# FFN gate and up products: a seven-product 2×2 block scheme over the first four k tiles, with operand sums formed by accumulating DMA and activation buffers split over shared slots

A Trainium2 kernel in Tile, reviewed for correctness before it was run.

## The reference

~~~python
import jax, jax.numpy as jnp
from jax import lax
import numpy as np
D_MODEL = 2048
BATCH = 1
SEQ = 256
DEPTH = 1
BRANCH_W = D_MODEL // 2
N_BRANCH = 3
EPS = 1e-6
CONV_W = 4
LRU_BLOCKS = 16
LRU_BLOCK = BRANCH_W // LRU_BLOCKS
LRU_C = 8.0
GDN_HEADS = 8
GDN_HEAD_DIM = BRANCH_W // GDN_HEADS
GDN_CHUNK = 64
RWKV_HEAD = 64
RWKV_HEADS = BRANCH_W // RWKV_HEAD
RWKV_W_RANK = 64
RWKV_A_RANK = 64
RWKV_G_RANK = 160
RWKV_GN_EPS = 64e-5
RWKV_COLS = 3 * BRANCH_W + RWKV_W_RANK + RWKV_A_RANK + RWKV_G_RANK
D_FF = ((8 * D_MODEL // 3 + 255) // 256) * 256
IN_SIZES = (BRANCH_W, BRANCH_W,
            3 * BRANCH_W, BRANCH_W, GDN_HEADS, GDN_HEADS,
            RWKV_COLS,
            N_BRANCH * D_MODEL)
N_IN = sum(IN_SIZES)
kernel_name = 'hybrid_rglru_gdn_rwkv7_block'
def split_cols(t, sizes):
    idx = [int(i) for i in np.cumsum(sizes)[:-1]]
    return jnp.split(t, idx, axis=-1)
def rms_norm(x, w):
    xf = x.astype(jnp.float32)
    y = xf * lax.rsqrt(jnp.mean(xf * xf, axis=-1, keepdims=True) + EPS)
    return (y * w.astype(jnp.float32)).astype(x.dtype)
def l2_normalize(t):
    return t * lax.rsqrt(jnp.sum(t * t, axis=-1, keepdims=True) + EPS)
def causal_depthwise_conv(x, w, b=None):
    k = w.shape[0]
    xp = jnp.pad(x, ((0, 0), (k - 1, 0), (0, 0)))
    y = lax.conv_general_dilated(xp, w[:, None, :].astype(x.dtype), window_strides=(1,), padding='VALID',
                                 dimension_numbers=('NWC', 'WIO', 'NWC'), feature_group_count=x.shape[-1])
    return y if b is None else y + b.astype(x.dtype)
def rglru_branch(x_in, gate_in, conv_w, conv_b, w_a, b_a, w_x, b_x, lam):
    dtype = x_in.dtype
    xc = causal_depthwise_conv(x_in, conv_w, conv_b).astype(jnp.float32)
    B, S, C = xc.shape
    xb = xc.reshape(B, S, LRU_BLOCKS, LRU_BLOCK)
    r = jax.nn.sigmoid(jnp.einsum('bsgi,gij->bsgj', xb, w_a.astype(jnp.float32)).reshape(B, S, C) + b_a)
    i = jax.nn.sigmoid(jnp.einsum('bsgi,gij->bsgj', xb, w_x.astype(jnp.float32)).reshape(B, S, C) + b_x)
    log_a = -LRU_C * r * jax.nn.softplus(-lam.astype(jnp.float32))
    a = jnp.exp(log_a)
    u = jnp.sqrt(-jnp.expm1(2.0 * log_a)) * (i * xc)
    def combine(left, right):
        a_l, b_l = left
        a_r, b_r = right
        return a_l * a_r, a_r * b_l + b_r
    _, h = lax.associative_scan(combine, (a, u), axis=1)
    return (jax.nn.gelu(gate_in.astype(jnp.float32)) * h).astype(dtype)
def chunk_gated_delta_rule(q, k, v, g, beta):
    B, S, H, Dk = q.shape
    Dv = v.shape[-1]
    C = GDN_CHUNK
    N = S // C
    def to_chunks(t):
        return jnp.moveaxis(t.reshape(B, N, C, H, -1), 3, 1)
    q, k, v = to_chunks(q), to_chunks(k), to_chunks(v)
    g = to_chunks(g[..., None])[..., 0]
    beta = to_chunks(beta[..., None])[..., 0]
    gc = jnp.cumsum(g, axis=-1)
    causal = jnp.tril(jnp.ones((C, C), bool))
    strict = jnp.tril(jnp.ones((C, C), bool), -1)
    decay = jnp.exp(jnp.where(causal, gc[..., :, None] - gc[..., None, :], -jnp.inf))
    kk = jnp.einsum('bhnid,bhnjd->bhnij', k, k)
    m = jnp.where(strict, beta[..., :, None] * kk * decay, 0.0)
    a_mat = m + jnp.eye(C, dtype=m.dtype)
    rhs = jnp.concatenate([beta[..., None] * v, (beta * jnp.exp(gc))[..., None] * k], axis=-1)
    sol = lax.linalg.triangular_solve(a_mat, rhs, left_side=True, lower=True, unit_diagonal=True)
    u_v, w_k = sol[..., :Dv], sol[..., Dv:]
    attn = jnp.where(causal, jnp.einsum('bhnid,bhnjd->bhnij', q, k) * decay, 0.0)
    q_dec = q * jnp.exp(gc)[..., None]
    k_dec = k * jnp.exp(gc[..., -1:] - gc)[..., None]
    g_last = jnp.exp(gc[..., -1])
    xs = tuple(jnp.moveaxis(t, 2, 0) for t in (u_v, w_k, attn, q_dec, k_dec, g_last))
    def step(state, inp):
        u_v_c, w_k_c, attn_c, q_c, k_c, gl = inp
        u = u_v_c - jnp.einsum('bhck,bhkv->bhcv', w_k_c, state)
        o = jnp.einsum('bhck,bhkv->bhcv', q_c, state) + jnp.einsum('bhij,bhjv->bhiv', attn_c, u)
        state = state * gl[..., None, None] + jnp.einsum('bhck,bhcv->bhkv', k_c, u)
        return state, o
    s0 = jnp.zeros((B, H, Dk, Dv), q.dtype)
    _, o = lax.scan(step, s0, xs)
    return jnp.transpose(o, (1, 0, 3, 2, 4)).reshape(B, S, H, Dv)
def gated_deltanet_branch(qkv, z, beta_raw, alpha_raw, conv_w, a_log, dt_bias, norm_w):
    dtype = qkv.dtype
    B, S, _ = qkv.shape
    qkv = jax.nn.silu(causal_depthwise_conv(qkv, conv_w).astype(jnp.float32))
    q, k, v = (t.reshape(B, S, GDN_HEADS, GDN_HEAD_DIM) for t in jnp.split(qkv, 3, axis=-1))
    q = l2_normalize(q) * (GDN_HEAD_DIM ** -0.5)
    k = l2_normalize(k)
    beta = jax.nn.sigmoid(beta_raw.astype(jnp.float32))
    g = -jnp.exp(a_log.astype(jnp.float32)) * jax.nn.softplus(alpha_raw.astype(jnp.float32) + dt_bias.astype(jnp.float32))
    o = chunk_gated_delta_rule(q, k, v, g, beta)
    o = o * lax.rsqrt(jnp.mean(o * o, axis=-1, keepdims=True) + EPS) * norm_w.astype(jnp.float32)
    o = o * jax.nn.silu(z.astype(jnp.float32)).reshape(B, S, GDN_HEADS, GDN_HEAD_DIM)
    return o.reshape(B, S, BRANCH_W).astype(dtype)
def rwkv7_branch(slab, mu, w0, w_up, a0, a_up, g_up, k_k, k_a, r_k, ln_w, ln_b):
    dtype = slab.dtype
    f32 = jnp.float32
    s = slab.astype(f32)
    prev = jnp.pad(s, ((0, 0), (1, 0), (0, 0)))[:, :-1]
    s = s + (prev - s) * mu.astype(f32)
    r, k, v, w_lo, a_lo, g_lo = split_cols(s, (BRANCH_W, BRANCH_W, BRANCH_W, RWKV_W_RANK, RWKV_A_RANK, RWKV_G_RANK))
    B, S, _ = r.shape
    w = -jax.nn.softplus(-(w0.astype(f32) + jnp.tanh(w_lo) @ w_up.astype(f32))) - 0.5
    a = jax.nn.sigmoid(a0.astype(f32) + a_lo @ a_up.astype(f32))
    g = jax.nn.sigmoid(g_lo) @ g_up.astype(f32)
    def heads(t):
        return t.reshape(B, S, RWKV_HEADS, RWKV_HEAD)
    kk = l2_normalize(heads(k * k_k.astype(f32)))
    k = k * (1.0 + (a - 1.0) * k_a.astype(f32))
    r_h, k_h, v_h, a_h = heads(r), heads(k), heads(v), heads(a)
    dec = heads(jnp.exp(-jnp.exp(w)))
    xs = tuple(jnp.moveaxis(t, 1, 0) for t in (r_h, dec, k_h, v_h, kk, a_h))
    def step(state, inp):
        r_t, d_t, k_t, v_t, kk_t, a_t = inp
        sa = jnp.einsum('bhvk,bhk->bhv', state, -kk_t)
        state = (state * d_t[:, :, None, :] + sa[..., None] * (kk_t * a_t)[:, :, None, :]
                 + v_t[..., None] * k_t[:, :, None, :])
        return state, jnp.einsum('bhvk,bhk->bhv', state, r_t)
    s0 = jnp.zeros((B, RWKV_HEADS, RWKV_HEAD, RWKV_HEAD), f32)
    _, out = lax.scan(step, s0, xs)
    out = jnp.moveaxis(out, 0, 1)
    mean = jnp.mean(out, axis=-1, keepdims=True)
    var = jnp.mean(jnp.square(out - mean), axis=-1, keepdims=True)
    out = ((out - mean) * lax.rsqrt(var + RWKV_GN_EPS)).reshape(B, S, BRANCH_W) * ln_w.astype(f32) + ln_b.astype(f32)
    bonus = jnp.sum(r_h * k_h * r_k.astype(f32), axis=-1, keepdims=True) * v_h
    return ((out + bonus.reshape(B, S, BRANCH_W)) * g).astype(dtype)
def hybrid_mixer(h, w_in, lru_conv_w, lru_conv_b, lru_w_a, lru_b_a, lru_w_x, lru_b_x, lru_lambda,
                 gdn_conv_w, gdn_a_log, gdn_dt_bias, gdn_norm_w,
                 rwkv_mu, rwkv_w0, rwkv_w_up, rwkv_a0, rwkv_a_up, rwkv_g_up, rwkv_k_k, rwkv_k_a, rwkv_r_k,
                 rwkv_ln_w, rwkv_ln_b, w_branch, w_out):
    B, S, D = h.shape
    p = h @ w_in
    lru_x, lru_g, qkv, z, beta_raw, alpha_raw, rw, gate_raw = split_cols(p, IN_SIZES)
    y_a = rglru_branch(lru_x, lru_g, lru_conv_w, lru_conv_b, lru_w_a, lru_b_a, lru_w_x, lru_b_x, lru_lambda)
    y_b = gated_deltanet_branch(qkv, z, beta_raw, alpha_raw, gdn_conv_w, gdn_a_log, gdn_dt_bias, gdn_norm_w)
    y_c = rwkv7_branch(rw, rwkv_mu, rwkv_w0, rwkv_w_up, rwkv_a0, rwkv_a_up, rwkv_g_up, rwkv_k_k, rwkv_k_a,
                       rwkv_r_k, rwkv_ln_w, rwkv_ln_b)
    gates = jax.nn.sigmoid(gate_raw.astype(jnp.float32)).astype(h.dtype).reshape(B, S, N_BRANCH, D)
    mixed = (gates[:, :, 0] * (y_a @ w_branch[0]) + gates[:, :, 1] * (y_b @ w_branch[1])
             + gates[:, :, 2] * (y_c @ w_branch[2]))
    return mixed @ w_out
def swiglu(h, w_gate, w_up, w_down):
    return (jax.nn.silu(h @ w_gate) * (h @ w_up)) @ w_down
def setup_inputs(seed: int = 0) -> dict:
    key = jax.random.key(seed)
    ks = iter(jax.random.split(key, 48))
    f32 = jnp.float32
    L, D, BW = DEPTH, D_MODEL, BRANCH_W
    def normal(shape, scale):
        return jax.random.normal(next(ks), shape, f32) * scale
    def unif(shape, lo, hi):
        return jax.random.uniform(next(ks), shape, f32, lo, hi)
    def gain(shape):
        return 1.0 + normal(shape, 0.02)
    u = unif((L, BW), 0.9, 0.999)
    a_base = u ** (1.0 / LRU_C)
    lru_lambda = jnp.log(a_base) - jnp.log1p(-a_base)
    dt = jnp.exp(unif((L, GDN_HEADS), float(np.log(1e-3)), float(np.log(1e-1))))
    gdn_dt_bias = dt + jnp.log(-jnp.expm1(-dt))
    return {
        'x': jax.random.normal(next(ks), (BATCH, SEQ, D), f32),
        'norm_mix_pre': gain((L, D)),
        'norm_mix_post': gain((L, D)),
        'norm_ffn_pre': gain((L, D)),
        'norm_ffn_post': gain((L, D)),
        'w_in': normal((L, D, N_IN), D ** -0.5),
        'lru_conv_w': normal((L, CONV_W, BW), CONV_W ** -0.5),
        'lru_conv_b': normal((L, BW), 0.02),
        'lru_w_a': normal((L, LRU_BLOCKS, LRU_BLOCK, LRU_BLOCK), LRU_BLOCK ** -0.5),
        'lru_b_a': normal((L, BW), 0.02),
        'lru_w_x': normal((L, LRU_BLOCKS, LRU_BLOCK, LRU_BLOCK), LRU_BLOCK ** -0.5),
        'lru_b_x': normal((L, BW), 0.02),
        'lru_lambda': lru_lambda,
        'gdn_conv_w': normal((L, CONV_W, 3 * BW), CONV_W ** -0.5),
        'gdn_a_log': jnp.log(unif((L, GDN_HEADS), 1.0, 16.0)),
        'gdn_dt_bias': gdn_dt_bias,
        'gdn_norm_w': gain((L, GDN_HEAD_DIM)),
        'rwkv_mu': unif((L, RWKV_COLS), 0.0, 1.0),
        'rwkv_w0': unif((L, BW), -6.0, -1.0),
        'rwkv_w_up': normal((L, RWKV_W_RANK, BW), 0.05),
        'rwkv_a0': normal((L, BW), 0.1),
        'rwkv_a_up': normal((L, RWKV_A_RANK, BW), 0.05),
        'rwkv_g_up': normal((L, RWKV_G_RANK, BW), RWKV_G_RANK ** -0.5),
        'rwkv_k_k': 0.85 + normal((L, BW), 0.02),
        'rwkv_k_a': gain((L, BW)),
        'rwkv_r_k': normal((L, RWKV_HEADS, RWKV_HEAD), 0.1),
        'rwkv_ln_w': gain((L, BW)),
        'rwkv_ln_b': normal((L, BW), 0.02),
        'w_branch': normal((L, N_BRANCH, BW, D), BW ** -0.5),
        'w_out': normal((L, D, D), D ** -0.5),
        'ffn_w_gate': normal((L, D, D_FF), D ** -0.5),
        'ffn_w_up': normal((L, D, D_FF), D ** -0.5),
        'ffn_w_down': normal((L, D_FF, D), D_FF ** -0.5),
    }
def reference(x, norm_mix_pre, norm_mix_post, norm_ffn_pre, norm_ffn_post, w_in,
              lru_conv_w, lru_conv_b, lru_w_a, lru_b_a, lru_w_x, lru_b_x, lru_lambda,
              gdn_conv_w, gdn_a_log, gdn_dt_bias, gdn_norm_w,
              rwkv_mu, rwkv_w0, rwkv_w_up, rwkv_a0, rwkv_a_up, rwkv_g_up, rwkv_k_k, rwkv_k_a, rwkv_r_k,
              rwkv_ln_w, rwkv_ln_b, w_branch, w_out, ffn_w_gate, ffn_w_up, ffn_w_down):
    for l in range(DEPTH):
        h = rms_norm(x, norm_mix_pre[l])
        h = hybrid_mixer(h, w_in[l], lru_conv_w[l], lru_conv_b[l], lru_w_a[l], lru_b_a[l], lru_w_x[l], lru_b_x[l],
                         lru_lambda[l], gdn_conv_w[l], gdn_a_log[l], gdn_dt_bias[l], gdn_norm_w[l],
                         rwkv_mu[l], rwkv_w0[l], rwkv_w_up[l], rwkv_a0[l], rwkv_a_up[l], rwkv_g_up[l], rwkv_k_k[l],
                         rwkv_k_a[l], rwkv_r_k[l], rwkv_ln_w[l], rwkv_ln_b[l], w_branch[l], w_out[l])
        x = x + rms_norm(h, norm_mix_post[l])
        h = rms_norm(x, norm_ffn_pre[l])
        h = swiglu(h, ffn_w_gate[l], ffn_w_up[l], ffn_w_down[l])
        x = x + rms_norm(h, norm_ffn_post[l])
    return x
_first_inputs = setup_inputs
def setup_inputs(seed=0):
    import zlib
    import numpy as np
    out = dict(_first_inputs(seed))
    spreads = {}
    factors = {'norm_mix_post': 3.465,
     'norm_ffn_pre': 3.314,
     'norm_ffn_post': 4.814,
     'lru_b_a': 8.0,
     'lru_b_x': 8.0,
     'gdn_norm_w': 5.013,
     'rwkv_w_up': 5.862,
     'rwkv_k_k': 7.904,
     'rwkv_k_a': 5.296,
     'rwkv_ln_w': 5.534,
     'rwkv_ln_b': 6.52}
    for name, (base, spread) in spreads.items():
        noise = np.random.default_rng([zlib.crc32(name.encode()), seed]).standard_normal(out[name].shape)
        drawn = base * np.exp(spread * noise) if base else spread * noise
        out[name] = __import__('jax').numpy.asarray(drawn.astype(out[name].dtype))
    for name, factor in factors.items():
        out[name] = (out[name] * factor).astype(out[name].dtype)
    return out
_narrow_inputs = setup_inputs
def setup_inputs(seed=0):
    out = dict(_narrow_inputs(seed))
    wider = {'norm_ffn_post': 3.92,
     'lru_conv_b': 4.33,
     'lru_b_a': 12.0,
     'lru_b_x': 10.29,
     'gdn_norm_w': 3.56,
     'rwkv_k_k': 5.91,
     'rwkv_ln_w': 3.55,
     'rwkv_ln_b': 3.55}
    for name, times in wider.items():
        mean = out[name].mean()
        out[name] = (mean + times * (out[name] - mean)).astype(out[name].dtype)
    return out
_drawn_inputs = setup_inputs
def setup_inputs(seed=0):
    import zlib
    import numpy as np
    out = dict(_drawn_inputs(seed))
    spreads = {}
    factors = {}
    for name, (base, spread) in spreads.items():
        noise = np.random.default_rng([zlib.crc32(name.encode()), seed]).standard_normal(out[name].shape)
        drawn = base * np.exp(spread * noise) if base else spread * noise
        out[name] = __import__('jax').numpy.asarray(drawn.astype(out[name].dtype))
    for name, factor in factors.items():
        out[name] = (out[name] * factor).astype(out[name].dtype)
    return out
~~~

## The kernel before

This version passed the check below.

Parts that the change does not touch are left out, as marked.

~~~python
import contextlib
import numpy as np
import concourse.bass as bass
import concourse.tile as tile
from concourse import mybir
F32 = mybir.dt.float32
F32R = mybir.dt.float32r
AF = mybir.ActivationFunctionType
ALU = mybir.AluOpType
AX = mybir.AxisListType
P = 128
T = 256
D = 2048
KD = D // P
BW = 1024
FF = 5632
KF = FF // P
EPS = 1e-6
GN_EPS = 64e-5
FIRST = 1 << 20
LATE = 6
AHEAD = 10
FILL = (0, 2, 2, 1)
EXPM05 = float(np.exp(-0.5))
OFF_LX, OFF_LG, OFF_Q, OFF_K, OFF_V, OFF_Z = 0, 1024, 2048, 3072, 4096, 5120
OFF_BETA, OFF_ALPHA, OFF_R, OFF_RK, OFF_RV, OFF_LO, OFF_GATE = 6144, 6152, 6160, 7184, 8208, 9232, 9520
BLK_LX, BLK_LG, BLK_Q, BLK_K, BLK_V, BLK_Z, BLK_R, BLK_RK, BLK_RV = 0, 4, 8, 12, 16, 20, 24, 28, 32
class Cols:
    def __init__(self):
        self.at, self.n = {}, 0
    def add(self, name, n):
        self.at[name] = self.n
        self.n += n
PAR = Cols()
for _n, _w in (("n1", 16), ("n3", 16), ("lcw", 32), ("lcb", 8), ("lba", 8), ("lbx", 8), ("lam", 8), ("gcw", 96),
               ("gnw", 1), ("muk", 8), ("mur", 8), ("muv", 8), ("mulo", 3), ("w0", 8), ("a0", 8), ("kk", 8),
               ("ka", 8), ("rk", 8), ("lnw", 8), ("lnb", 8), ("alog", 1), ("dtb", 1)):
    PAR.add(_n, _w)
CST = Cols()
for _n, _w in (("id", 128), ("rmask", 256), ("gmask", 128), ("bones", 128), ("rid64", 64), ("d16", 16), ("blk16", 32),
               ("low16", 32), ("top64", 1), ("half0", 1), ("half1", 1)):
    CST.add(_n, _w)
def constants():
    c = np.zeros((P, CST.n), np.float32)
    p = np.arange(P)[:, None]
    j = np.arange(P)[None, :]
    q, i = p % 64, np.arange(64)[None, :]
    def put(name, a):
        c[:, CST.at[name]:CST.at[name] + a.shape[1]] = a
    put("id", p == j)
    put("rmask", np.concatenate([i >= q, i > q, i > q, i >= q], 1))
    put("gmask", j >= p)
    put("bones", p // 64 == j // 64)
    put("rid64", q == i)
    put("d16", p % 16 == np.arange(16)[None, :])
    r, i = p % 32, np.arange(32)[None, :]
    put("blk16", r // 16 == i // 16)
    put("low16", (r >= 16) & (i < 16))
    put("half0", q < 32)
    put("half1", q >= 32)
    put("top64", p < 64)
    return c
def lay_out(inp):
    f = {k: np.asarray(v) for k, v in inp.items()}
# ... lines 65 to 85 left out
                      ("rk", "rwkv_r_k"), ("lnw", "rwkv_ln_w"), ("lnb", "rwkv_ln_b")):
        put(name, cm(f[key][0].reshape(-1)))
    par[64:72, PAR.at["alog"]] = f["gdn_a_log"][0]
    par[64:72, PAR.at["dtb"]] = f["gdn_dt_bias"][0]
    w = f["w_in"][0]
    lo = np.zeros((D, 384), np.float32)
    lo[:, 0:288] = w[:, OFF_LO:OFF_GATE]
    lo[:, 288:296] = w[:, OFF_BETA:OFF_BETA + 8]
    lo[:, 320:328] = w[:, OFF_ALPHA:OFF_ALPHA + 8]
    def blocks(w, width):
        g = min(2048 // width, w.shape[0] // P)
        return w.reshape(-1, g, P, w.shape[1] // width, width).transpose(3, 0, 2, 1, 4)
    w_in = np.concatenate([w[:, :OFF_BETA], w[:, OFF_R:OFF_LO]], 1)
    lru = np.zeros((P, 8, 2, P), np.float32)
    for g, key in enumerate(("lru_w_a", "lru_w_x")):
        b = f[key][0].reshape(8, 2, 64, 64)
        for h in range(2):
            lru[h * 64:(h + 1) * 64, :, g, h * 64:(h + 1) * 64] = b[:, h].transpose(1, 0, 2)
    up = np.zeros((P, 3, BW), np.float32)
    up[:64, 0] = f["rwkv_w_up"][0]
    up[64:, 0] = f["rwkv_a_up"][0]
    up[:, 1] = f["rwkv_g_up"][0, :128]
    up[:32, 2] = f["rwkv_g_up"][0, 128:]
    return {
        "x": f["x"][0], "xt": f["x"][0].T.reshape(4, 4, P, T).transpose(0, 2, 1, 3), "par": par, "cst": constants(), "w_lo": blocks(lo[:, :256], 256), "w_lo2": blocks(lo[:, 256:], 128), "lru": lru, "up": up,
        "n2": f["norm_mix_post"], "n4": f["norm_ffn_post"], "w_in": blocks(w_in, 256), "w_mix": blocks(w[:, OFF_GATE:], 512),
        "w_branch": np.stack([blocks(f["w_branch"][0, i], 512) for i in range(3)]),
        "w_out": blocks(f["w_out"][0], 512), "w_gate": blocks(f["ffn_w_gate"][0], 512),
        "w_up": blocks(f["ffn_w_up"][0], 512), "w_down": blocks(f["ffn_w_down"][0], 512),
    }
class Builder:
    def __init__(self, tc):
        self.tc, self.nc = tc, tc.nc
        self.cp = []
        self.feeds, self.load, self.hold = [], None, None
        self.n = 0
        self.mixers = True
    def pool(self, name, bufs=1, space=None):
        kw = {} if space is None else {"space": space}
        m = self.tc.tile_pool(name=name, bufs=bufs, **kw)
        p = m.__enter__()
        self.cp.append(m)
        return p
    def drop(self):
        self.cp.pop().__exit__(None, None, None)
    def uid(self, s):
        self.n += 1
        return f"{s}_{self.n}"
    def consts(self, cp, par, cst):
        nc = self.nc
        self.par_t = cp.tile([P, PAR.n], F32, name="par_t")
        self.cst_t = cp.tile([P, CST.n], F32, name="cst_t")
        nc.scalar.dma_start(self.par_t, par)
        self.rest = lambda: nc.scalar.dma_start(self.cst_t, cst)
        self.ones = cp.tile([P, 1], F32, name="ones")
        nc.gpsimd.memset(self.ones, 1.0)
        self.mhalf = cp.tile([P, 1], F32, name="mhalf")
        nc.scalar.mul(self.mhalf, self.ones, -0.5)
        self.rst128 = cp.tile([P, 256], F32, name="rst128")
        nc.gpsimd.memset(self.rst128, 1.0)
        nc.gpsimd.memset(self.rst128.rearrange("p (a b) -> p a b", b=128)[:, :, 0:1], 0.0)
        self.rst64 = cp.tile([P, 512], F32, name="rst64")
        nc.gpsimd.memset(self.rst64, 1.0)
        nc.gpsimd.memset(self.rst64.rearrange("p (a b) -> p a b", b=64)[:, :, 0:1], 0.0)
    def par(self, name, i=0, n=1):
        o = PAR.at[name] + i
        return self.par_t[:, o:o + n]
    def cst(self, name, i=0, n=128):
        o = CST.at[name] + i
        return self.cst_t[:, o:o + n]
    def weights(self, wp, src, kts, width):
        nc, tc = self.nc, self.tc
        g = 2048 // width
        for k0 in range(0, kts, g):
            gk = min(g, kts - k0)
            raw = wp.tile([P, 2048], F32, name=self.uid("raw"), tag="raw", bufs=self.raw_bufs)
            ahead = FIRST if self.feeds else self.ahead
            rv = raw[:, :gk * width].rearrange("p (k c) -> p k c", c=width)
            n = gk // 2 if self.feeds else gk
            for i in range(0, gk, n):
                with tc.high_priority(ahead):
                    with tc.issue_after(self.load) if self.feeds and self.load else contextlib.nullcontext():
                        self.load = nc.sync.dma_start(rv[:, i:i + n], src[k0 // g][:, i:i + n]).ins
                    if self.feeds:
                        self.feeds.pop(0)()
            hg = 1024 // width
            for h0 in range(0, gk, hg):
                hk = min(hg, gk - h0)
                wh = wp.tile([P, 1024], F32R, name=self.uid("wh"), tag="wh", bufs=self.h_bufs)
                wl = wp.tile([P, 1024], F32R, name=self.uid("wl"), tag="wl", bufs=self.h_bufs)
                n = hk * width
                s = raw[:, h0 * width:h0 * width + n]
                with tc.high_priority(ahead):
                    nc.scalar.copy(wh[:, :n], s)
                with tc.high_priority(ahead), tc.issue_after(self.hold) if self.hold else contextlib.nullcontext():
                    nc.vector.tensor_tensor(wl[:, :n], s, wh[:, :n].bitcast(F32), ALU.subtract)
                hv = wh.rearrange("p (k c) -> p k c", c=width)
                lv = wl.rearrange("p (k c) -> p k c", c=width)
                for k in range(hk):
                    yield k0 + h0 + k, hv[:, k], lv[:, k]
    def warm_up(self, pp, n):
        ps = pp.tile([P, P], F32, name="warm", tag="mm", bufs=self.mm_bufs)
        for _ in range(n):
            self.nc.tensor.matmul(ps, self.rst128[:, 0:P], self.rst128[:, 0:P], start=True, stop=True)
    def block_b(self, wp, pp, src, xh, xl, kts, sink, width=256):
        for _ in self.block_b_steps(wp, pp, src, xh, xl, kts, sink, width):
            pass
    def block_b_steps(self, wp, pp, src, xh, xl, kts, sink, width=256):
        nc = self.nc
        ps = pp.tile([P, 2, 256], F32, name=self.uid("mm"), tag="mm", bufs=self.mm_bufs)
        nct = width // P
        for k, h, l in self.weights(wp, src, kts, width):
            for c in range(nct):
                hs, ls = h[:, c * P:(c + 1) * P], l[:, c * P:(c + 1) * P]
                o = ps[:, c]
                nc.tensor.matmul(o, hs, xh[:, k], start=(k == 0 and c == 0), stop=False, skip_group_check=True)
                nc.tensor.matmul(o, hs, xl[:, k], start=False, stop=False, skip_group_check=True)
                nc.tensor.matmul(o, ls, xh[:, k], start=False, stop=(k == kts - 1), skip_group_check=True)
            yield k
        with self.tc.high_priority(self.ahead_evac):
            sink(ps[:, :nct])
    def block_a(self, wp, pp, src, xh, xl, kts, sink, last=False):
        for _ in self.block_a_steps(wp, pp, src, xh, xl, kts, sink, last):
            pass
    def block_a_steps(self, wp, pp, src, xh, xl, kts, sink, last=False):
        nc = self.nc
        self.turn = 1 - getattr(self, "turn", 0)
        tag, n = ("mm", self.mm_bufs) if self.turn or self.mixers else ("ptg", self.ps_bufs["ptg"])
        ps = [pp.tile([P, 512], F32, name=self.uid("mm"), tag=tag, bufs=n) for _ in range(2)]
        kept = []
        def products(t, k, h, l):
            ts = slice(t * P, (t + 1) * P)
            nc.tensor.matmul(ps[t], xh[:, k, ts], h, start=(k == 0), stop=False)
            nc.tensor.matmul(ps[t], xh[:, k, ts], l, start=False, stop=False)
            return nc.tensor.matmul(ps[t], xl[:, k, ts], h, start=False, stop=(k == kts - 1))
        for k, h, l in self.weights(wp, src, kts, 512):
            mm = products(0, k, h, l)
            kept.append((k, h, l))
            if not last or k < kts - LATE:
                for a in kept:
                    products(1, *a)
                kept = []
            yield k
        with self.tc.issue_after(mm.ins):
            for a in kept:
                products(1, *a)
        with self.tc.high_priority(self.ahead_evac):
            sink(ps)
    def split_channels(self, pp, src, dh, dl, k0, t):
        nc = self.nc
        ps = pp.tile([P, 4, P], F32, name=self.uid("tp"), tag="ptr", bufs=self.ps_bufs["ptr"])
        for k in range(4):
            nc.tensor.transpose(ps[:, k], src[:, k * P:(k + 1) * P], self.cst("id"))
        o = slice(t * P, (t + 1) * P)
        nc.scalar.copy(dh[:, k0:k0 + 4, o], ps)
        nc.vector.tensor_tensor(dl[:, k0:k0 + 4, o], ps, dh[:, k0:k0 + 4, o].bitcast(F32), ALU.subtract)
    def rstd(self, pool, ssq, n, scale, eps, width=None):
        nc = self.nc
        width = width or n
        r = pool.tile([P, width], F32, name=self.uid("rstd"), tag=f"rstd{width}{self.tmp_tag}", bufs=2)[:, 0:n]
        nc.vector.tensor_scalar(r, ssq, scale, eps, ALU.mult, ALU.add)
        nc.gpsimd.tensor_tensor(r, r, self.mhalf.to_broadcast([P, n]), ALU.pow)
        return r
    def to_channels(self, pp, group, w, dh, dl):
        nc = self.nc
        for k0 in range(0, KD, 4):
            for t in range(2):
                src = group(t, k0)
                ps = pp.tile([P, 4, P], F32, name=self.uid("tp"), tag="ptr", bufs=self.ps_bufs["ptr"])
                for k in range(4):
                    nc.tensor.transpose(ps[:, k], src[:, k * P:(k + 1) * P], self.cst("id"))
                o = slice(t * P, (t + 1) * P)
                for k in range(4):
                    last = nc.scalar.activation(dh[:, k0 + k, o], ps[:, k], AF.Identity, scale=self.par(w, k0 + k))
                for k in range(4):
                    res = nc.vector.scalar_tensor_tensor(dl[:, k0 + k, o], ps[:, k], self.par(w, k0 + k),
                                                   dh[:, k0 + k, o].bitcast(F32), ALU.mult, ALU.subtract)
                self.hold = self.hold or (res.ins if t else None)
        return last.ins
    def tmp(self, s="tmp"):
        return self.mp.tile([P, 512], F32, name=self.uid(s), tag=self.tmp_tag, bufs=self.tmp_bufs[self.tmp_tag])
    def u4(self, s="u4"):
        return self.up.tile([P, 1024], F32, name=self.uid(s), tag="u4", bufs=self.u4_bufs)
    def u8(self, s="u8"):
        return self.up.tile([P, 2048], F32, name=self.uid(s), tag="u8", bufs=2)
    def psum(self, s="px"):
        tag = "ptr" if self.tmp_tag == "tr" else "ptg"
        return self.pp.tile([P, 512], F32, name=self.uid(s), tag=tag, bufs=self.ps_bufs[tag])
    def slab(self, lead, n=2):
        tag = f"slab{lead}"
        t = self.mp.tile([P, n, 256 + lead], F32, name=self.uid(tag), tag=tag, bufs=self.slab_bufs)
        if lead:
            self.nc.gpsimd.memset(t[:, :, 0:lead], 0.0)
        return t
    def scaled(self, out, ps):
        self.nc.vector.tensor_tensor(out, ps, self.rbc.unsqueeze(1).to_broadcast([P, ps.shape[1], T]), ALU.mult)
    def put_dram(self, func):
        nc = self.nc
        d = self.dp.tile([P, 512], F32, name=self.uid("keep"))
        def sink(ps):
            t = self.sp.tile([P, 512], F32, name=self.uid("stage"), tag="stage", bufs=self.stage_bufs)
            self.scaled(t.rearrange("p (c t) -> p c t", c=2), ps)
            if func != AF.Copy:
                nc.scalar.activation(t, t, func)
            nc.scalar.dma_start(d, t)
        return sink, d
    def get(self, d, s):
        t = self.tmp(s)
        self.nc.sync.dma_start(t, d)
        return t
    def token_shift(self, out, s, mu, n):
        nc = self.nc
        nc.vector.tensor_tensor(out, s[:, :, 0:256], s[:, :, 1:257], ALU.subtract)
        for c in range(n):
            nc.vector.scalar_tensor_tensor(out[:, c], out[:, c], mu(c), s[:, c, 1:257], ALU.mult, ALU.add)
    def solve16(self, C, xc, rows):
# ... lines 302 to 304 left out
        for j in range(15):
# ... lines 306 to 308 left out
            nc.vector.tensor_tensor(t, t, xc[:, :, j:j + 1].to_broadcast([P, nu, m]), ALU.mult)
            nc.vector.tensor_tensor(xc[:, :, j + 1:16], xc[:, :, j + 1:16], t, ALU.subtract)
    def inverse64(self, C, diag, block, transposed):
        nc, nu = self.nc, C.shape[1]
        n = nu * 32
        for i in range(4):
            for h in range(2):
                s = diag(i, h)
                c = C[32 * i:32 * i + 32]
                c = c.rearrange("p (u n) t -> p u n t", n=s.shape[2]) if len(s.shape) == 4 else c
                half = self.cst("blk16", 16 * h, 1)[32 * i:32 * i + 32]
                if h:
                    nc.vector.scalar_tensor_tensor(c, s, half, c, ALU.mult, ALU.add)
                else:
                    nc.scalar.activation(c, s, AF.Copy, scale=half)
        xc = yield
        v32 = lambda t: t.rearrange("p (u t) -> p u t", t=32)
        bc = lambda m: m.unsqueeze(1).to_broadcast([P, nu, 32])
        quad = [slice(32 * i, 32 * i + 32) for i in range(4)]
        c0, c1 = slice(0, 32), slice(32, 64)
        D, DT, W, W1 = (v32(self.tmp(x)[:, 0:n]) for x in ("D", "DT", "W", "W1"))
        nc.vector.tensor_tensor(D.rearrange("p u (d t) -> p u d t", d=2), xc.unsqueeze(2).to_broadcast([P, nu, 2, 16]),
# ... lines 331 to 341 left out
        for u in range(nu):
            for i in range(4):
                nc.tensor.matmul(ps[quad[i], u], W[quad[i], u], D[quad[i], u], start=True, stop=True)
        nc.vector.tensor_tensor(D, D, ps, ALU.subtract)
        nc.vector.transpose(flat(DT), flat(D))
        full = lambda x: self.tmp(x)[:, 0:2 * n].rearrange("p (u t) -> p u t", t=64)
# ... lines 348 to 351 left out
        for i in (1, 3):
            nc.scalar.copy(W1[quad[i]], ps[quad[i]])
        out = []
        for x, d, lhs, rhs, o in (("X", D, W1, D, 0), ("XT", DT, D, W1, 1))[:1 + transposed]:
            X = full(x)
            for c, m in ((c0, "half0"), (c1, "half1")):
                nc.vector.tensor_scalar(X[:, :, c], d, self.cst(m, 0, 1), None, ALU.mult)
            ps = v32(self.psum()[:, 0:n])
            for u in range(nu):
                for i in (1, 3):
                    nc.tensor.matmul(ps[quad[i - 1 + o], u], lhs[quad[i], u], rhs[quad[i], u], start=True, stop=True)
            for i in (0, 2):
                nc.scalar.mul(X[quad[i + o], :, (c1, c0)[o]], ps[quad[i + o]], -1.0)
            out.append(X)
        return out
    def rwkv_lo(self, lo, lo2):
        los = self.mp.tile([P, 3, 256], F32, name="los")
# ... lines 369 to 373 left out
        self.in_turn(los[:32, 2], los[:32, 2], AF.Sigmoid)
    def in_turn(self, *a, **kw):
        with self.tc.issue_after(self.started):
            self.started = self.nc.scalar.activation(*a, **kw).ins
    def rwkv_quarter(self, q, kS, rS, vS, up, y, C):
        nc, mp = self.nc, self.mp
        los = self.los
        c0 = 2 * q
        upt = mp.tile([P, 3, 256], F32, name=self.uid("upt"), tag="upt", bufs=1)
        with self.tc.issue_after(self.started):
            nc.scalar.dma_start(upt[:, 0:2], up[:, 0:2, q * 256:(q + 1) * 256])
            nc.scalar.dma_start(upt[:32, 2], up[:32, 2, q * 256:(q + 1) * 256])
        two = lambda t: t.rearrange("p (c t) -> p c t", c=2)
        cs_ = lambda c: slice(c * P, (c + 1) * P)
        ks, rs, vs = self.tmp("ks"), self.tmp("rs"), self.tmp("vs")
        for d, s, mu in ((ks, kS, "muk"), (rs, rS, "mur"), (vs, vS, "muv")):
# ... lines 390 to 406 left out
        pc = mp.tile([P, 2, 4], F32, name=self.uid("pc"), tag="pc", bufs=2)
# ... lines 408 to 475 left out
        X, = yield from self.inverse64(C, lambda i, h: st8[32 * i:32 * i + 32, :, (i < 2)::2,
# ... lines 477 to 480 left out
        S = None
        for n in range(4):
# ... lines 483 to 493 left out
            R = mp.tile([P, 256], F32, name=self.uid("R"), tag="R" + self.tmp_tag, bufs=2)
# ... lines 495 to 505 left out
            if n < 3:
# ... lines 507 to 511 left out
                Sn = mp.tile([P, 2, P], F32, name=self.uid("S"), tag="S", bufs=2)
# ... lines 513 to 519 left out
                S = Sn
        wv = lambda t: t.rearrange("p (n t) -> p n t", t=64)
        o8 = wv(ot)
        m8 = mp.tile([P, 8], F32, name=self.uid("m8"), tag="m8", bufs=4)
# ... lines 524 to 528 left out
        v8 = mp.tile([P, 8], F32, name=self.uid("v8"), tag="m8", bufs=4)
# ... lines 530 to 559 left out
    def gates(self, lo):
        nc, mp = self.nc, self.mp
        gt = mp.tile([P, 256], F32, name="gt")
        t1 = mp.tile([P, 256], F32, name="gt1", tag="R" + self.tmp_tag, bufs=2)
        t2 = mp.tile([P, 256], F32, name="gt2", tag="R" + self.tmp_tag, bufs=2)
        b, a = slice(32, 40), slice(64, 72)
        self.in_turn(gt[b], lo[b, 0, 1:257], AF.Sigmoid)
        ea = mp.tile([P, 1], F32, name="ea")
        s4 = self.s4 = mp.tile([P, 8], F32, name="s4")
        t = mp.tile([P, 8], F32, name="s4t")
# ... lines 570 to 585 left out
        self.gcT = mp.tile([P, 2, 8], F32, name="gcT")
        self.btT = mp.tile([P, 2, 8], F32, name="btT")
# ... lines 588 to 595 left out
    def gdn_pair(self, q_, qS, kS, vS, sz, y, C):
# ... lines 597 to 631 left out
        eg = mp.tile([P, 2, P], F32, name=self.uid("eg"), tag="eg", bufs=1)
        nc.scalar.activation(eg, pb.rearrange("p (i n t) -> p i n t", i=2, n=2)[:, :, 1], AF.Exp)
        nc.vector.tensor_tensor(h4(dm), h4(dm), self.cst("gmask").unsqueeze(1).to_broadcast([P, 4, P]), ALU.mult)
        U, A = self.tmp("U"), self.tmp("A")
# ... lines 636 to 651 left out
        kd = mp.tile([P, 2, P], F32, name=self.uid("kd"), tag="kd", bufs=2)
# ... lines 653 to 657 left out
        J, JT = yield from self.inverse64(C, lambda i, h: h4(U)[32 * i:32 * i + 32, :, 32 * i + 16 * h:32 * i + 16 * h + 16],
# ... lines 659 to 664 left out
        W = v64(self.tmp("W"))
# ... lines 666 to 670 left out
        X = self.tmp("X")
# ... lines 672 to 679 left out
        S = mp.tile([P, 2, P], F32, name=self.uid("gS"), tag="kd", bufs=2)
# ... lines 681 to 689 left out
        R = mp.tile([P, 2, P], F32, name=self.uid("gR"), tag="R" + self.tmp_tag, bufs=2)
# ... lines 691 to 706 left out
        v4 = mp.tile([P, 4], F32, name=self.uid("v4"), tag="v4", bufs=2)
# ... lines 708 to 715 left out
    def lru_quarter(self, q, xS, gg, lru, y):
# ... lines 717 to 719 left out
        lw = mp.tile([P, 2, 2, P], F32, name=self.uid("lw"), tag="lw", bufs=1)
# ... lines 721 to 751 left out
        nc.vector.tensor_tensor(h, h, gg, ALU.mult)
        nc.sync.dma_start(y[:, q * 512:(q + 1) * 512], h)
def build(tc, aps, out):
    nc = tc.nc
    b = Builder(tc)
    b.tmp_tag = "tr"
    b.raw_bufs, b.h_bufs, b.mm_bufs = 3, 3, 3
    b.ps_bufs = {"ptr": 2, "ptg": 3}
    b.tmp_bufs, b.slab_bufs, b.u4_bufs, b.stage_bufs = {"tr": 9, "tg": 7, "tl": 4}, 3, 6, 3
    b.ahead = b.ahead_evac = None
    pp = b.pp = b.pool("pp", space=bass.MemoryType.PSUM)
    b.dp = b.pool("dram", space=bass.MemoryType.DRAM)
    cp = b.pool("const")
    wp = b.pool("wp")
    xp = b.pool("xp")
    w_in = aps["w_in"]
    def acts(s):
        return (xp.tile([P, KD, T], F32R, name=f"{s}h", tag="xh"), xp.tile([P, KD, T], F32R, name=f"{s}l", tag="xl"))
    sp = b.sp = b.pool("sp")
    b.up = b.pool("u4p")
    mp = b.mp = b.pool("mp")
    xh, xl = acts("x")
    xt = [b.u4("x") for _ in range(4)]
    with tc.high_priority(FIRST):
        b.consts(cp, aps["par"], aps["cst"])
        b.warm_up(pp, 13)
    def feed(i):
        with tc.issue_after(b.load):
            b.load = nc.sync.dma_start(xt[i], aps["xt"][i].rearrange("p k t -> p (k t)")).ins
        xv = xt[i].rearrange("p (k t) -> p k t", k=4)
        for k in range(4):
            kk = 4 * i + k
            b.started = nc.scalar.activation(xh[:, kk], xv[:, k], AF.Identity, scale=b.par("n1", kk)).ins
            nc.vector.scalar_tensor_tensor(xl[:, kk], xv[:, k], b.par("n1", kk), xh[:, kk].bitcast(F32),
                                           ALU.mult, ALU.subtract)
    b.feeds = [lambda i=i: feed(i) for i in range(4)]
    def input_rms():
# ... lines 789 to 800 left out
    def by_token(r):
        b.rbc = sp.tile([P, T], F32, name=b.uid("rbc"), tag="rbc", bufs=1)
        ps = b.psum()
        for t in range(2):
            nc.tensor.transpose(ps[:, t * P:(t + 1) * P], r[t].to_broadcast([P, P]), b.cst("id"))
        nc.scalar.copy(b.rbc, ps[:, 0:T])
    def cols(o, sink):
        b.block_b(wp, pp, w_in[o], xh, xl, KD, sink)
    def kept(o, func=AF.Copy):
        sink, d = b.put_dram(func)
        cols(o, sink)
        return d
    y = [b.dp.tile([P, 2048], F32, name=f"y{i}") for i in range(3)]
    b.tmp_tag = "tr"
    lo, lo2 = b.slab(1), b.slab(1)
    def raw_slab(t):
        return lambda ps: nc.scalar.copy(t[:, 0:ps.shape[1], 1:257], ps)
    b.block_b(wp, pp, aps["w_lo"][0], xh, xl, KD, raw_slab(lo))
    with tc.issue_after(b.started):
        b.rest()
    input_rms()
    b.block_b(wp, pp, aps["w_lo2"][0], xh, xl, KD, raw_slab(lo2), width=128)
    b.scaled(lo[:, :, 1:257], lo[:, :, 1:257])
    b.scaled(lo2[:, 0:1, 1:257], lo2[:, 0:1, 1:257])
# ... lines 825 to 827 left out
    def direct(o, lead):
        t = b.slab(lead)
        cols(o, lambda ps: b.scaled(t[:, :, lead:lead + T], ps))
        return t
    ahead = []
    def gate_block(j, dst):
        def sink(ps):
            for t in range(2):
                nc.scalar.activation(dst(t), ps[t], AF.Sigmoid, scale=b.rtok[t])
        b.block_a(wp, pp, aps["w_mix"][j], xh, xl, KD, sink)
    def stage(s):
        return sp.tile([P, 512], F32, name=b.uid(s), tag="stage", bufs=b.stage_bufs)
    def fill(n):
        for _ in range(n):
            d = b.dp.tile([P, 2, 512], F32, name=b.uid("keep"))
            g = [stage("stage") for _ in range(2)]
            gate_block(len(ahead), lambda t: g[t])
            for t in range(2):
                nc.scalar.dma_start(d[:, t], g[t])
            ahead.append(d)
    def lru(q):
        s = direct(BLK_LX + q, 3)
        g = kept(BLK_LG + q, AF.Gelu_apprx_tanh)
        b.tmp_tag = "tl"
        b.lru_quarter(q, s, b.get(g, "gg"), aps["lru"], y[0])
    for q in range(4):
        s = [direct(o + q, 1) for o in (BLK_RK, BLK_R, BLK_RV)]
        b.tmp_tag = "tr"
        sv = b.u8("sv")[:, 0:5 * 192].rearrange("p (i u t) -> p i u t", i=5, t=16)
        C, xc = sv[:, 0], sv[:, 1]
        rwkv = b.rwkv_quarter(q, *s, aps["up"], y[2], C[:, 0:8])
        next(rwkv)
        s = [direct(o + q, 3) for o in (BLK_Q, BLK_K, BLK_V)]
        z = kept(BLK_Z + q, AF.Silu)
        b.tmp_tag = "tg"
        gdn = b.gdn_pair(q, *s, b.get(z, "z"), y[1], C[:, 8:12])
        next(gdn)
        b.solve16(C, xc, [sv[:, i] for i in range(2, 5)])
        lru(q)
        for tag, part, x in (("tr", rwkv, xc[:, 0:8]), ("tg", gdn, xc[:, 8:12])):
            b.tmp_tag = tag
            with contextlib.suppress(StopIteration):
                part.send(x)
        fill(FILL[q])
    fill(AHEAD - len(ahead))
    mixed = [[None] * 4 for _ in range(2)]
    split = {}
    class Parts:
        def __init__(self, t):
            self.t = t
        def __getitem__(self, ix):
            return self.t[ix[1] // 4][(slice(None), ix[1] % 4) + ix[2:]]
    def branch(br):
        v4 = lambda t: t.rearrange("p (k t) -> p k t", k=4)
        yh, yl = [], []
        for i in range(2):
            yf = b.u4("yf")
            nc.sync.dma_start(yf, y[br][:, i * 1024:(i + 1) * 1024])
            h, l = b.u4("yh").bitcast(F32R), b.u4("yl").bitcast(F32R)
            nc.scalar.copy(h, yf)
            nc.vector.tensor_tensor(l, yf, h.bitcast(F32), ALU.subtract)
            yh.append(v4(h))
            yl.append(v4(l))
        for j in range(4):
            g = [stage("gate") for _ in range(2)]
            if 4 * br + j < AHEAD:
                for t in range(2):
                    nc.sync.dma_start(g[t], ahead[4 * br + j][:, t])
            else:
                gate_block(4 * br + j, lambda t: g[t])
            def sink(ps, j=j, g=g):
                for t in range(2):
# ... lines 900 to 906 left out
                    nc.vector.tensor_tensor(m, m, g[t], ALU.add)
            b.block_a(wp, pp, aps["w_branch"][br, j], Parts(yh), Parts(yl), 8, sink)
            if br == 2:
                for t in range(2):
                    b.split_channels(pp, mixed[t][:, j * 512:(j + 1) * 512], *split["m"], 4 * j, t)
    branch(0)
    branch(1)
    b.drop()
    b.mixers = False
    fp = b.pool("fp")
    mh = fp.tile([P, KD, T], F32R, name="mh")
    ml = fp.tile([P, KD, T], F32R, name="ml")
    split["m"] = mh, ml
    branch(2)
    def full(pool, name, src, **kw):
        t = pool.tile([P, D], F32, name=name, **kw)
        nc.scalar.dma_start(t, src.to_broadcast([P, D]))
        return t
    n2 = full(fp, "n2", aps["n2"])
    x1 = []
    for t in range(2):
        x1.append(fp.tile([P, D], F32, name=f"x1_{t}"))
        nc.scalar.dma_start(x1[t], aps["x"][t * P:(t + 1) * P])
    def product_a(w, ah, al, kts, hm, nw, ssq, rms):
        for j in range(4):
            b.ahead_evac = FIRST if j == 3 else None
            js = slice(j * 512, (j + 1) * 512)
            def sink(ps, j=j, js=js):
                for t in range(2):
                    junk = sp.tile([P, 512], F32, name=b.uid("junk"), tag="stage", bufs=b.stage_bufs)
# ... lines 937 to 939 left out
                    nc.vector.tensor_tensor(hm[:, t, js], ps[t], nw[:, js], ALU.mult)
            b.block_a(wp, pp, w[j], ah, al, kts, sink, j == 3)
        b.ahead_evac = None
    hm = fp.tile([P, 2, D], F32, name="hm")
    ssq = fp.tile([P, 2, 4], F32, name="ssq")
    tots = [fp.tile([P, 6], F32, name=f"tot{t}") for t in range(2)]
    r1 = []
    def rms1(t):
        nc.vector.tensor_reduce(tots[t][:, 0:1], ssq[:, t], AX.X, ALU.add)
        r1.append(b.rstd(fp, tots[t][:, 0:1], 1, 1.0 / D, EPS))
    product_a(aps["w_out"], mh, ml, KD, hm, n2, ssq, rms1)
    x1d = [b.dp.tile([P, D], F32, name=f"x1d{t}") for t in range(2)]
    xh, xl = acts("h")
    with tc.high_priority(FIRST):
        def group(t, k0):
            js = slice(k0 * P, (k0 + 4) * P)
            nc.vector.scalar_tensor_tensor(x1[t][:, js], hm[:, t, js], r1[t], x1[t][:, js], ALU.mult, ALU.add)
            return x1[t][:, js]
        last = b.to_channels(pp, group, "n3", xh, xl)
    with tc.high_priority(None), tc.issue_after(last):
        rs = []
        for t in range(2):
            for j in range(4):
                js = slice(j * 512, (j + 1) * 512)
                junk = sp.tile([P, 512], F32, name=b.uid("junk"), tag="stage", bufs=b.stage_bufs)
                nc.scalar.activation(junk, x1[t][:, js], AF.Square, accum_out=tots[t][:, 2 + j:3 + j])
            nc.vector.tensor_reduce(tots[t][:, 1:2], tots[t][:, 2:6], AX.X, ALU.add)
            rs.append(b.rstd(cp, tots[t][:, 1:2], 1, 1.0 / D, EPS))
    for t in range(2):
        nc.sync.dma_start(x1d[t], x1[t])
    b.drop()
    b.drop()
    ap_ = b.pool("ap")
    ah = ap_.tile([P, KF, T], F32R, name="ah")
    al = ap_.tile([P, KF, T], F32R, name="al")
    for j in range(FF // 512):
        g = [stage("silu") for _ in range(2)]
        def gate(ps, g=g):
            for t in range(2):
                nc.scalar.activation(g[t], ps[t], AF.Silu, scale=rs[t])
        def up(ps, g=g):
            for t in range(2):
                nc.vector.scalar_tensor_tensor(g[t], ps[t], rs[t], g[t], ALU.mult, ALU.mult)
        steps = [b.block_a_steps(wp, pp, aps[w][j], xh, xl, KD, f) for w, f in (("w_gate", gate), ("w_up", up))]
        if j == 0:
            for _ in range(0, KD, 4):
                for st in steps:
                    for _ in range(4):
                        next(st)
        for st in steps:
            for _ in st:
                pass
        b.hold = None
        for t in range(2):
            b.split_channels(pp, g[t], ah, al, 4 * j, t)
    x1 = []
    for t in range(2):
        x1.append(ap_.tile([P, D], F32, name=f"x1r{t}"))
        nc.gpsimd.dma_start(x1[t], x1d[t])
    n4 = full(xp, "n4", aps["n4"], tag="xl")
    od = xp.tile([P, 2, D], F32, name="od", tag="xh")
    ssq = ap_.tile([P, 2, 4], F32, name="ssq2")
    r4 = []
    def rms4(t):
        tot = ap_.tile([P, 1], F32, name=f"tot4{t}")
        nc.vector.tensor_reduce(tot, ssq[:, t], AX.X, ALU.add)
        r4.append(b.rstd(ap_, tot, 1, 1.0 / D, EPS))
    product_a(aps["w_down"], ah, al, KF, od, n4, ssq, rms4)
    for t in range(2):
        o = [od[:, t, j * 512:(j + 1) * 512] for j in range(4)]
        x = [x1[t][:, j * 512:(j + 1) * 512] for j in range(4)]
        for j in (3, 2):
            nc.scalar.activation(o[j], o[j], AF.Identity, scale=r4[t])
        for j in (0, 1, 3, 2):
            if j < 2:
                nc.vector.scalar_tensor_tensor(o[j], o[j], r4[t], x[j], ALU.mult, ALU.add)
            else:
                nc.vector.tensor_tensor(o[j], o[j], x[j], ALU.add)
            (nc.sync, nc.scalar)[j % 2].dma_start(out[t * P:(t + 1) * P, j * 512:(j + 1) * 512], o[j])
    while b.cp:
        b.drop()
_OUT = (T, D)
def kernel(**inputs):
    import concourse.bacc as bacc
    from concourse.bass_utils import run_bass_kernel_spmd
    nc = bacc.Bacc("TRN2", target_bir_lowering=False, num_devices=1)
    arrays, aps = {}, {}
    for name, a in lay_out(inputs).items():
        a = np.ascontiguousarray(a)
        arrays[f"in_{name}_dram"] = a
        aps[name] = nc.dram_tensor(f"in_{name}_dram", a.shape, mybir.dt.from_np(a.dtype), kind="ExternalInput").ap()
    out = nc.dram_tensor("out_0_dram", _OUT, F32, kind="ExternalOutput").ap()
    with tile.TileContext(nc, schedule_with_timeline_sim=True) as tc:
        build(tc, aps, out)
    r = run_bass_kernel_spmd(nc, [arrays], core_ids=[0])
    return r.results[0]["out_0_dram"].reshape(1, T, D)
~~~

## The change

For column blocks 1 to 8 of the feed-forward layer, the first 512 contraction rows of gate and up are treated as one 2×2 block product (token halves by k halves, k halves by up/gate) and computed with seven block products in place of eight. The activation sums are formed once after block 0. The weight sums are formed by loading a block and adding others to it with accumulating DMAs on the gpsimd queue. The remaining twelve k tiles accumulate into the same PSUM banks, and the scratch space comes from splitting `ah`/`al` and borrowing the `x1r` slots.

~~~diff
--- before.py
+++ after.py
@@ -19,8 +19,9 @@
 GN_EPS = 64e-5
 FIRST = 1 << 20
 LATE = 6
 AHEAD = 10
+SEVEN = 9
 FILL = (0, 2, 2, 1)
 EXPM05 = float(np.exp(-0.5))
 OFF_LX, OFF_LG, OFF_Q, OFF_K, OFF_V, OFF_Z = 0, 1024, 2048, 3072, 4096, 5120
 OFF_BETA, OFF_ALPHA, OFF_R, OFF_RK, OFF_RV, OFF_LO, OFF_GATE = 6144, 6152, 6160, 7184, 8208, 9232, 9520
@@ -112,8 +113,16 @@
         "w_branch": np.stack([blocks(f["w_branch"][0, i], 512) for i in range(3)]),
         "w_out": blocks(f["w_out"][0], 512), "w_gate": blocks(f["ffn_w_gate"][0], 512),
         "w_up": blocks(f["ffn_w_up"][0], 512), "w_down": blocks(f["ffn_w_down"][0], 512),
     }
+class Halves:
+    def __init__(self, a, b, n):
+        self.a, self.b, self.n = a, b, n
+    def __getitem__(self, i):
+        p, k, c = i
+        if isinstance(k, int):
+            return self.a[p, k, c] if k < self.n else self.b[p, k - self.n, c]
+        return self.a[i] if k.stop <= self.n else self.b[p, k.start - self.n:k.stop - self.n, c]
 class Builder:
     def __init__(self, tc):
         self.tc, self.nc = tc, tc.nc
         self.cp = []
@@ -152,12 +161,19 @@
         return self.par_t[:, o:o + n]
     def cst(self, name, i=0, n=128):
         o = CST.at[name] + i
         return self.cst_t[:, o:o + n]
-    def weights(self, wp, src, kts, width):
+    def split(self, wp, s):
+        h = wp.tile([P, 1024], F32R, name=self.uid("wh"), tag="wh", bufs=self.h_bufs)
+        l = wp.tile([P, 1024], F32R, name=self.uid("wl"), tag="wl", bufs=self.h_bufs)
+        with self.tc.high_priority(self.ahead):
+            self.nc.scalar.copy(h, s)
+            self.nc.vector.tensor_tensor(l, s, h.bitcast(F32), ALU.subtract)
+        return h.rearrange("p (k c) -> p k c", c=512), l.rearrange("p (k c) -> p k c", c=512)
+    def weights(self, wp, src, kts, width, first=0):
         nc, tc = self.nc, self.tc
         g = 2048 // width
-        for k0 in range(0, kts, g):
+        for k0 in range(first, kts, g):
             gk = min(g, kts - k0)
             raw = wp.tile([P, 2048], F32, name=self.uid("raw"), tag="raw", bufs=self.raw_bufs)
             ahead = FIRST if self.feeds else self.ahead
             rv = raw[:, :gk * width].rearrange("p (k c) -> p k c", c=width)
@@ -969,33 +985,134 @@
         nc.sync.dma_start(x1d[t], x1[t])
     b.drop()
     b.drop()
     ap_ = b.pool("ap")
-    ah = ap_.tile([P, KF, T], F32R, name="ah")
-    al = ap_.tile([P, KF, T], F32R, name="al")
+    ah = Halves(ap_.tile([P, 4 * SEVEN, T], F32R, name="ah"), None, 4 * SEVEN)
+    al = Halves(ap_.tile([P, 4 * SEVEN, T], F32R, name="al"), None, 4 * SEVEN)
+    def sums():
+        t = ap_.tile([P, 2, D // 2], F32, name="sums", tag="x1r0")
+        x = t[:, 0].rearrange("p (k t) -> p k t", k=4)
+        o = t[:, 1].rearrange("p (i k t) -> p i k t", i=4, k=2)
+        nc.vector.tensor_tensor(x, xh[:, 0:4].bitcast(F32), xl[:, 0:4].bitcast(F32), ALU.add)
+        a = [[x[:, 2 * c:2 * c + 2, r * P:(r + 1) * P] for c in range(2)] for r in range(2)]
+        for i, (p, q, op) in enumerate(((a[1][0], a[1][1], ALU.subtract), (o[:, 0], a[0][0], ALU.subtract),
+                                        (a[0][0], a[1][0], ALU.subtract), (a[0][1], o[:, 1], ALU.add))):
+            nc.vector.tensor_tensor(o[:, i], p, q, op)
+        sp_ = ap_.tile([P, 2, 4, 2, P], F32R, name="S", tag="x1r1")
+        nc.scalar.copy(sp_[:, 0], o)
+        nc.vector.tensor_tensor(sp_[:, 1], o, sp_[:, 0].bitcast(F32), ALU.subtract)
+        return sp_
+    def gate_up(j, S, g):
+        A = ap_.tile([P, 2048], F32, name=b.uid("A"), tag="ta")
+        B = ap_.tile([P, 2048], F32, name=b.uid("B"), tag="tb")
+        ta, tb = B[:, 1024:2048], ap_.tile([P, 1024], F32, name=b.uid("T"), tag="x1r0")
+        b11, b21, b22 = A[:, 0:1024], A[:, 1024:2048], B[:, 0:1024]
+        src = {"b11": aps["w_up"][j][0][:, 0:2], "b21": aps["w_up"][j][0][:, 2:4],
+               "b12": aps["w_gate"][j][0][:, 0:2], "b22": aps["w_gate"][j][0][:, 2:4]}
+        def load(o, n, q=nc.sync, **kw):
+            with tc.high_priority(b.ahead):
+                q.dma_start(o.rearrange("p (k c) -> p k c", c=512), src[n], **kw)
+        def first_sum():
+            load(ta, "b11")
+            load(ta, "b12", nc.gpsimd, accum_op=ALU.add)
+            load(b11, "b11")
+            load(b22, "b22")
+        def other_sum():
+            load(tb, "b12")
+            load(tb, "b22", nc.gpsimd, accum_op=ALU.add)
+            load(b21, "b21")
+        def more(n):
+            load(ta, n, nc.gpsimd, accum_op=ALU.add)
+        X, Z = [pp.tile([P, 512], F32, name=b.uid("mm"), tag="mm", bufs=b.mm_bufs) for _ in range(2)]
+        Y, W = [pp.tile([P, 512], F32, name=b.uid("mm"), tag="ptg", bufs=b.ps_bufs["ptg"]) for _ in range(2)]
+        begun = []
+        def mm(ps, lhs, rhs, stop=False):
+            first = not any(ps is q for q in begun)
+            if first:
+                begun.append(ps)
+            nc.tensor.matmul(ps, lhs, rhs, start=first, stop=stop, skip_group_check=True)
+        def act(r, c):
+            return [m[:, 2 * c:2 * c + 2, r * P:(r + 1) * P] for m in (xh, xl)]
+        def s_(i):
+            return S[:, 0, i], S[:, 1, i]
+        def seventh(ps, a, w):
+            h, l = b.split(wp, w)
+            for k in range(2):
+                mm(ps, a[0][:, k], h[:, k])
+                mm(ps, a[0][:, k], l[:, k])
+                mm(ps, a[1][:, k], h[:, k], k == 1)
+        def usual(it, ps, n):
+            for _ in range(n):
+                k, h, l = next(it)
+                for t in range(2):
+                    ts = slice(t * P, (t + 1) * P)
+                    mm(ps[t], xh[:, k, ts], h)
+                    mm(ps[t], xh[:, k, ts], l)
+                    mm(ps[t], xl[:, k, ts], h, k == KD - 1)
+        def keep(ps, scale=1.0):
+            t = ap_.tile([P, 512], F32, name=b.uid("m"), tag="m", bufs=4)
+            nc.scalar.activation(t, ps, AF.Copy if isinstance(scale, float) else AF.Identity, scale=scale)
+            return t
+        it = b.weights(wp, aps["w_gate"][j], KD, 512, first=4)
+        first_sum()
+        other_sum()
+        seventh(Y, s_(0), ta)
+        n5 = keep(Y, rs[0])
+        more("b22")
+        usual(it, (W, Y), 2)
+        seventh(X, act(0, 0), b11)
+        m1 = keep(X)
+        usual(it, (W, Y), 2)
+        seventh(X, s_(1), ta)
+        nc.vector.scalar_tensor_tensor(n5, X, rs[0], n5, ALU.mult, ALU.subtract)
+        more("b21")
+        usual(it, (W, Y), 2)
+        seventh(Z, act(0, 1), b21)
+        usual(it, (W, Y), 2)
+        seventh(X, s_(2), tb)
+        u3 = keep(X, rs[1])
+        usual(it, (W, Y), 2)
+        seventh(W, s_(3), b22)
+        usual(it, (W, Y), 2)
+        seventh(X, act(1, 1), ta)
+        for t, ps, m in ((0, W, n5), (1, Y, u3)):
+            nc.vector.scalar_tensor_tensor(g[t], ps, rs[t], m, ALU.mult, ALU.subtract)
+            nc.scalar.activation(g[t], g[t], AF.Silu)
+        usual(b.weights(wp, aps["w_up"][j], KD, 512, first=4), (Z, X), KD - 4)
+        nc.vector.tensor_tensor(m1, Z, m1, ALU.add)
+        for t, src in ((0, m1), (1, X)):
+            nc.vector.scalar_tensor_tensor(g[t], src, rs[t], g[t], ALU.mult, ALU.mult)
     for j in range(FF // 512):
         g = [stage("silu") for _ in range(2)]
         def gate(ps, g=g):
             for t in range(2):
                 nc.scalar.activation(g[t], ps[t], AF.Silu, scale=rs[t])
         def up(ps, g=g):
             for t in range(2):
                 nc.vector.scalar_tensor_tensor(g[t], ps[t], rs[t], g[t], ALU.mult, ALU.mult)
-        steps = [b.block_a_steps(wp, pp, aps[w][j], xh, xl, KD, f) for w, f in (("w_gate", gate), ("w_up", up))]
-        if j == 0:
-            for _ in range(0, KD, 4):
-                for st in steps:
-                    for _ in range(4):
-                        next(st)
-        for st in steps:
-            for _ in st:
-                pass
+        if 0 < j < SEVEN:
+            gate_up(j, S, g)
+        else:
+            if j == SEVEN:
+                ah.b = ap_.tile([P, KF - 4 * SEVEN, T], F32R, name="ah1", tag="ta")
+                al.b = ap_.tile([P, KF - 4 * SEVEN, T], F32R, name="al1", tag="tb")
+            steps = [b.block_a_steps(wp, pp, aps[w][j], xh, xl, KD, f) for w, f in (("w_gate", gate), ("w_up", up))]
+            if j == 0:
+                for _ in range(0, KD, 4):
+                    for st in steps:
+                        for _ in range(4):
+                            next(st)
+            for st in steps:
+                for _ in st:
+                    pass
+            if j == 0:
+                S = sums()
         b.hold = None
         for t in range(2):
             b.split_channels(pp, g[t], ah, al, 4 * j, t)
     x1 = []
     for t in range(2):
-        x1.append(ap_.tile([P, D], F32, name=f"x1r{t}"))
+        x1.append(ap_.tile([P, D], F32, name=f"x1r{t}", tag=f"x1r{t}"))
         nc.gpsimd.dma_start(x1[t], x1d[t])
     n4 = full(xp, "n4", aps["n4"], tag="xl")
     od = xp.tile([P, 2, D], F32, name="od", tag="xh")
     ssq = ap_.tile([P, 2, 4], F32, name="ssq2")
~~~

## The check

The check is the build for the chip, then a run in the instruction-level simulator with its race detector on. The run must end, and the outputs must be finite and agree with the reference within bounds. The ways it can end:

A. it passes
B. a data race: two accesses to the same memory (SBUF, PSUM or DRAM) that nothing orders, a PSUM bank conflict among them
C. a semaphore race: a wait that different increments can meet, or an increment or clear that is not ordered with a wait and can change what the wait sees
D. deadlock or hang: instructions wait on each other for ever, whether the build finds the cycle, the simulator stops, or the run times out
E. NaN or inf turns up in an output or on the way
F. wrong values: finite, but they differ from the reference by more than the check allows
G. a read of memory that was never written or still holds another tile's data, or an access out of bounds
H. the build refuses the kernel: no space, an operand or instruction that the hardware rules do not allow, or a check of the builder such as low-precision accumulation
I. the chip stops the program with an error

## The review, before the run

**Algebra.** Write A for activations and B = [[up k0:2, gate k0:2], [up k2:4, gate k2:4]].
- `sums` gives o0 = A21−A22, o1 = o0−A11, o2 = A11−A21, o3 = A12+o1.
- `ta` is successively B11+B12, then +B22, then +B21. `tb` is B12+B22.
- X grows as A11·B11, +o1·(B11+B12+B22), +o2·tb, +A22·(sum of all four). That is Winograd's form with signs flipped, and it ends as up for tokens 1.
- Gate 0 is rs0·W − n5, with n5 = rs0·(A11·B11 + o1·ta − o0·ta). Gate 1 is rs1·Y − u3, and Y still holds o0·ta.
- Up 0 is Z + m1.

All four blocks expand to the right products.

**Trips.** `usual(it, (W, Y), 2)` occurs six times, so 12 = KD−4. `first=4` starts at `src[1]`. Each pair of steps uses exactly one `wh`/`wl` pair, so three slots per tag keep turning over.

**PSUM.** X and Z use tag `mm` (3 banks); Y and W use `ptg` (3); `ptr` has 2; the total is 8. Each bank is one full [128, 512] fp32 tile. `begun` compares tile objects by identity, so exactly one `start=True` reaches each bank. Later matmuls add after a `stop`; the stop flag leaves the written-bits alone, as the Trainium skill's PSUM page says, and `skip_group_check=True` is given. Reads of X by ACT and DVE are separated by PE writes in code. Tile orders each read against the next matmul.

**Accumulating DMA.** The plain load of `ta` is on sync and the add is on gpsimd. They write the same bytes, so the write-after-write dependency makes the add wait. `more("b22")` and `more("b21")` each follow a `split` that reads `ta`, so reads and writes alternate under tracked dependencies. The DMA engines page allows accumulation only from gpsimd, which is the queue used. Dtypes are fp32 on both sides.

**Slots.** `ta`, `tb`, `x1r0` and `x1r1` each have one buffer. Every tile's last reader precedes the next tile's first write in code order:
- A(j) ends at `seventh(Z, act(0, 1), b21)`.
- T(j) ends at the `tb` product.
- B(j) ends at the last `ta` product.
- S ends in block 8, before `x1r1` is loaded.

`m` needs three tiles per trip and has four. `stage` is used as before. Program order is therefore a valid order with no slot cycle. `src` is rebound only in the last loop, after all loads.

**Space.** The new pool takes 2×36864 (`ah`, `al`) + 2×8192 (`ta`, `tb`) + 2×8192 (`x1r`) + 4×2048 (`m`) = 114688 bytes per partition, plus about 160 of small tiles. The earlier phase held `u4p` (6×4096 + 2×8192 = 40960) with `fp` (visible tiles 73728 plus about 160) over the same base. The new phase asks for no more than one that already fitted.

**Indices.** `Halves` sees int k from `weights`, and slices 4j:4j+4. The border at 36 falls between j=8 and j=9, so no slice straddles it. `ah.b` and `al.b` are set before the first write at j=9. S is [P,2,4,2,128] = 8192 bytes, and `s_(i)` gives [P,2,128].

**Numerics.** Both S and the summed weights are split into high and low F32R parts, as in the existing path. Sums are at most four terms and cover a quarter of K. The two token halves have similar magnitude, so cancellation costs a small factor on fp32-level error.

**Uninitialised reads.** Each of `b11`, `b21`, `b22`, `ta`, `tb` is loaded whole before its first split.

**Least trust.** The accumulating loads in `first_sum`, `other_sum` and `more` deserve the least: a new DMA form here, whose ordering depends wholly on Tile treating it as a write of `ta`/`tb`. Next is the scheduler's handling of single-buffer tags under `high_priority`. Neither shows a concrete hole.

A 0.80, B 0.04, C 0.01, D 0.05, E 0.01, F 0.04, G 0.01, H 0.03, I 0.01

Forecast: A

## The result

The version passed the check. It also gave the right result on a Trainium2 chip.

## Why

The riskiest place is the accumulating load. `load(ta, "b11")` goes out on sync and `load(ta, "b12", nc.gpsimd, accum_op=ALU.add)` on gpsimd, so queue order does not order them. Both write the same slice of the B tile, and Tile makes the second wait for the first. Each `more(...)` stands in code after the `split` that reads the older value of `ta`, so the add must wait for those reads. The race detector found no unordered access. Had `more("b22")` stood before `seventh(Y, s_(0), ta)`, Y would have held o0·(B11+B12+B22): finite, ordered and wrong.

The PSUM banks are next. X takes four block products and is read between them, then takes twelve ordinary k tiles. `first = not any(ps is q for q in begun)` gives each of X, Y, Z and W exactly one `start=True` per trip. A start on each block product would have cleared the bank's written-bits, and the next product would have replaced A11·B11. The reads in between copy partial sums at fixed points:
- `n5 = keep(Y, rs[0])` stands before the first `usual(it, (W, Y), 2)`. After that call, it would have carried gate rows of token half 1 into token half 0.
- `m1 = keep(X)` holds A11·B11 alone, before `s_(1)` is added.
- `u3 = keep(X, rs[1])` stands before A22 times the four-term sum is added.

The algebra closes over the first four k tiles:
- W − n5/rs0 gives A12·B22 + A11·B12.
- Y − u3/rs1 gives A22·B22 + A21·B12.
- X ends as A21·B11 + A22·B21.
- Z + m1 is A11·B11 + A12·B21.

Each scale matches its token half: `rs[0]` for `n5` and W, `rs[1]` for `u3` and Y.

The one-slot tags hold because every holder is finished in code before the next tenant's first write. A is last read by `seventh(Z, act(0, 1), b21)`. B is last read by `seventh(X, act(1, 1), ta)`. T is last read by `seventh(X, s_(2), tb)`. No holder waits for anything that comes after the next tenant, so no cycle over slots arises. `ah1` and `al1` take `ta` and `tb` only at j = 9, after the last `gate_up` trip, j = 8. `S` sits in `x1r1`, which is loaded again only after the column loop.

The split tags `wh` and `wl` are shared by `split` and `weights`. One trip takes 7 pairs from `seventh`, 6 from the gate stream and 6 from the up stream, 19 in all, through three slots. Each pair's matmuls stand in code before the next pair is made, so program order is a valid order with no slot cycle over these tags.

`Halves` works because its border, 4·9 = 36, is a multiple of 4 and `split_channels` writes `4 * j` to `4 * j + 4`. A border off that grid would have sent a straddling slice to `self.b` with a negative start.

One fragile spot is harmless as written. The last loop of `gate_up` rebinds `src`, which `load` reads late. All loads stand above it; a load moved below would index a tile with a name.

The evidence does not settle how near the error comes to its bound, how Tile records an accumulating DMA (as a write alone or as a read and a write), or how much SBUF is left. The 114688 bytes of large tiles come only from counting visible lines. No variant with one of these slips was run.

## On a chip

An accumulating DMA reads its destination and writes it later with nothing holding the bytes in between, so each add into `ta` or `tb` must wait for the full completion count of the write before it, after which that data has landed; the wait is left to Tile, and no line printed here shows it. This rests on the Trainium skill's page "DMA: Bandwidth & Descriptors" and on the `accum_op=ALU.add` lines. The reported chip run gave the right result, but it does not show the outcome under every timing.

## The review in hindsight

The review was right. The steps that decided it were the expansion of the four blocks, the count of starts per bank ("exactly one `start=True` reaches each bank") and the list of last readers for the one-slot tags. Together these closed wrong algebra, bank reuse and slot cycles by lines of code; the size of the rounding error was only argued.

It has one real gap. "Each pair of steps uses exactly one `wh`/`wl` pair, so three slots per tag keep turning over" counts only the ordinary stream. `split` draws seven more pairs per trip from the same two tags, between the steps of that stream. The conclusion stands because each `seventh` finishes with its pair before the next `usual` asks for one, but the count should have included them.

The ordering of the accumulating loads was taken from Tile's write-after-write rule rather than shown by a printed line. The review said so and named it the place of least trust; the pass with the race detector agrees with it.

## What to carry to other kernels

When a change builds sums in place with accumulating DMAs, list each write and each reader of the buffer in code order, and check that every reader sees the sum it is meant to see; an ordered schedule can still hold the wrong stage. When one PSUM bank gathers several products with reads in between, count the starts per bank and check which products stand before each read. When scratch borrows one-slot tags, write down each tenant's last reader against the next tenant's first write, and count every user of a shared tag.
